# A change to a kernel

A Trainium2 kernel in Tile for eight cores. Each change is traced through the code before it is run; then its result is given, and at the end why.

## The inputs

From the reference program:

~~~python
D_MODEL = 1024
BATCH = 1
SEQ = 256
DEPTH = 2
N_A_LAYERS = DEPTH // 2
N_B_LAYERS = DEPTH - N_A_LAYERS
HEAD_DIM = 64
MIX_WIDTH = D_MODEL
MAIN_WIDTH = 3 * MIX_WIDTH // 4
MEM_WIDTH = MIX_WIDTH // 4
CONV_CH = MAIN_WIDTH
CONV_K = 3
N_FOX_HEADS = MAIN_WIDTH // HEAD_DIM
FOX_WIDTH = N_FOX_HEADS * HEAD_DIM
N_MEM_HEADS = MEM_WIDTH // HEAD_DIM
N_MEM = 256
Q_BLOCK = 128
PEER_HEADS = 8
PEER_NKEYS = 128
PEER_N = PEER_NKEYS * PEER_NKEYS
PEER_DKEY = 256
PEER_HALF = PEER_DKEY // 2
PEER_TOPK = 16
PEER_CHUNK = 128
EPS = 1e-6
kernel_name = "yoco_shortconv_fox_memxattn_peer"
_drawn_inputs = setup_float32
def setup_float32(seed: int = 0) -> dict:
    key = jax.random.key(0)
    ks = jax.random.split(key, 20)
    f32 = jnp.float32
    d = D_MODEL
    def nrm(k, shape, scale):
        return jax.random.normal(k, shape, f32) * scale
    def gain(k, shape):
        return 1.0 + 0.02 * jax.random.normal(k, shape, f32)
    return {
        "x": nrm(ks[0], (BATCH, SEQ, d), 1.0),
        "mem": nrm(ks[1], (BATCH, N_MEM, d), 1.0),
        "g_mix": gain(ks[2], (DEPTH, d)),
        "w_in_a": nrm(ks[3], (N_A_LAYERS, d, 3 * CONV_CH + MEM_WIDTH), d ** -0.5),
        "conv_w": nrm(ks[4], (N_A_LAYERS, CONV_K, CONV_CH), CONV_K ** -0.5),
        "w_in_b": nrm(ks[5], (N_B_LAYERS, d, FOX_WIDTH + MEM_WIDTH), d ** -0.5),
        "w_out": nrm(ks[6], (DEPTH, MIX_WIDTH, d), MIX_WIDTH ** -0.5),
        "g_mem": gain(ks[7], (DEPTH, d)),
        "w_mem_kv": nrm(ks[8], (DEPTH, d, 2 * MEM_WIDTH), d ** -0.5),
        "g_kv": gain(ks[9], (d,)),
        "w_kv": nrm(ks[10], (d, 2 * FOX_WIDTH + N_FOX_HEADS), d ** -0.5),
        "b_f": 2.0 + 0.1 * jax.random.normal(ks[11], (N_FOX_HEADS,), f32),
        "g_ffn": gain(ks[12], (DEPTH, d)),
        "peer_wq": nrm(ks[13], (DEPTH, d, PEER_HEADS * PEER_DKEY), d ** -0.5),
        "peer_keys": nrm(ks[14], (DEPTH, PEER_HEADS, 2, PEER_NKEYS, PEER_HALF), PEER_HALF ** -0.5),
        "peer_u": nrm(ks[15], (DEPTH, PEER_N, d), d ** -0.5),
        "peer_v": nrm(ks[16], (DEPTH, PEER_N, d), PEER_TOPK ** -0.5),
        "g_final": gain(ks[17], (d,)),
    }
def setup_float32(seed=0):
    import zlib
    import numpy as np
    out = dict(_drawn_inputs(seed))
    spreads = {}
    factors = {'g_mem': 7.726, 'g_kv': 5.378, 'b_f': 4.577, 'g_final': 8.255, 'g_ffn': 3.56}
    for name, (base, spread) in spreads.items():
        noise = np.random.default_rng([zlib.crc32(name.encode()), seed]).standard_normal(out[name].shape)
        drawn = base * np.exp(spread * noise) if base else spread * noise
        out[name] = __import__('jax').numpy.asarray(drawn.astype(out[name].dtype))
    for name, factor in factors.items():
        out[name] = (out[name] * factor).astype(out[name].dtype)
    return out
def setup_inputs():
    return {k: jnp.asarray(v).astype(jnp.bfloat16) for k, v in setup_float32(0).items()}
~~~

## The kernel

This version passes the check below. Parts that the changes do not touch are left out, as marked.

~~~python
from concourse import mybir
import concourse.bass as bass
import concourse.dve_ops as dve_ops
from concourse.masks import make_identity
from concourse.kernels.custom_comms import mesh
BF = mybir.dt.bfloat16
F32 = mybir.dt.float32
I32 = mybir.dt.int32
A = mybir.AluOpType
AF = mybir.ActivationFunctionType
AX = mybir.AxisListType
ALL = ("core_a", "core_b", "hbm")
# ... lines 13 to 23 left out
class K:
# ... lines 25 to 27 left out
    def ld(s, out, in_, depth=None):
# ... lines 29 to 31 left out
        if s.gate is not None:
            deps.append(s.gate)
            s.gate = None
# ... lines 35 to 39 left out
        s.loads.append(i)
        return i
    def consts(s):
        nc, cp = s.nc, s.cp
        s.ident = cp.tile([128, 128], BF, name="ident")
        make_identity(nc, s.ident[:])
        s.ones_f = cp.tile([128, 128], F32, name="ones_f")
        nc.vector.memset(s.ones_f[:], 1.0)
        s.one_b = cp.tile([128, 1], BF, name="one_b")
        nc.vector.memset(s.one_b[:], 1.0)
        s.mhalf = cp.tile([128, 2], F32, name="mhalf")
        nc.vector.memset(s.mhalf[:], -0.5)
        s.ident_f = cp.tile([128, 128], F32, name="ident_f")
        nc.vector.tensor_copy(s.ident_f[:], s.ident[:])
        s.wu = cp.tile([128, 256], BF, name="wu")
        nc.vector.memset(s.wu[:], 1.0)
        s.warm(13)
    def warm(s, n, ac=False):
        ps = s.aps() if ac else s.mps()
        for i in range(n):
            s.nc.tensor.matmul(ps[:, 0:256], lhsT=s.wu[:, 0:128], rhs=s.wu[:], start=True, stop=True)
    def consts2(s):
        nc, cp = s.nc, s.cp
        s.io_i = cp.tile([128, 128], I32, name="io_i")
        nc.gpsimd.iota(s.io_i[:], pattern=[[1, 128]], base=0, channel_multiplier=0)
        s.io = cp.tile([128, 128, 8], BF, name="io")
        nc.gpsimd.tensor_copy(s.io[:], s.io_i[:].unsqueeze(2).broadcast_to([128, 128, 8]))
        s.io16 = cp.tile([128, 16], F32, name="io16")
        nc.gpsimd.tensor_copy(s.io16[:], s.io_i[:, 0:16])
        s.code = cp.tile([128, 54], I32, name="code")
# ... lines 70 to 74 left out
    def consts3(s):
        nc, cp = s.nc, s.cp
        s.tri = cp.tile([128, 256], F32, name="tri")
        nc.gpsimd.memset(s.tri[:], 1.0)
        nc.gpsimd.affine_select(out=s.tri[:], in_=s.tri[:], pattern=[[1, 256]],
                                compare_op=A.is_ge, fill=0.0, base=0, channel_multiplier=-1)
        s.caus = cp.tile([128, 128], F32, name="caus")
        nc.gpsimd.memset(s.caus[:], 0.0)
        nc.gpsimd.affine_select(out=s.caus[:], in_=s.caus[:], pattern=[[-1, 128]],
                                compare_op=A.is_ge, fill=-1.0e30, base=0, channel_multiplier=1)
    def tps(s, dt=BF, shape=(128, 1024)):
        return s.pp.tile(list(shape), dt, name="tp", tag="tp", bufs=2)
    def mps(s, shape=(128, 512)):
        return s.pp.tile(list(shape), F32, name="mm", tag="mm", bufs=3)
    def aps(s, shape=(128, 512)):
        return s.pp.tile(list(shape), F32, name="ac", tag="ac", bufs=3)
    def m1(s, shape, name, dt=F32):
        return s.wp.tile(shape, dt, name=name, tag="m1", bufs=9)
# ... lines 93 to 102 left out
    def rstd_of(s, ss, name, n=2):
        nc, wp = s.nc, s.wp
        ms = wp.tile([128, n], F32, name=name + "_ms")
        nc.vector.tensor_scalar(ms[:], ss, 1.0 / 1024, EPS, op0=A.mult, op1=A.add)
# ... lines 107 to 109 left out
    def send_x(s, x, name, stream, gain=None):
# ... lines 111 to 123 left out
        ps = s.mps()
        nc.tensor.matmul(ps[:, 0:1], lhsT=sq[:], rhs=s.one_b[:], start=True, stop=True)
        nc.scalar.copy(pay[:, 128:129], ps[:, 0:1])
        xg = wp.tile([128, 8, 129], F32, name=name + "_xg", tag="xg", bufs=2)
        mesh.tile_mesh_allgather_device(s.tc, xg[:], pay[:], "R p f -> S p R f", replica_groups=G8, stream=stream)
        yield xg
    def recv_x(s, xg, name):
        nc, wp = s.nc, s.wp
        ss = wp.tile([128, 1], F32, name=name + "_ss")
        s.arrived = nc.vector.tensor_reduce(ss[:], xg[:, :, 128:129].rearrange("p r b -> p b r"), axis=AX.X, op=A.add)
# ... lines 134 to 140 left out
    def spread(s, dgs, tp=False):
        ps = s.tps(F32, shape=(128, 256)) if tp else s.mps()
        for b, dg in enumerate(dgs):
            s.nc.tensor.matmul(ps[:, 128 * b:128 * b + 128], lhsT=s.ones_f[:], rhs=dg[:], start=True, stop=True)
        return ps
    def attend(s, units):
        nc, wp = s.nc, s.wp
        st = [dict() for _ in units]
# ... lines 149 to 153 left out
        def s1(i):
# ... lines 155 to 158 left out
            else:
                ls = s.m1([128, 256], "ls")
# ... lines 161 to 175 left out
        def s4(i):
            u, d = units[i], st[i]
            d["pt"] = s.tps(F32, shape=(128, 256))
            for kb in range(u[4] // 128):
                nc.tensor.transpose(d["pt"][:, 128 * kb:128 * kb + 128], d["p"][:, 128 * kb:128 * kb + 128], s.ident_f[:])
        def s5(i):
            u, d = units[i], st[i]
            d["pT"] = s.m1([128, 256], "pT")
            nc.scalar.copy(d["pT"][:, 0:u[4]], d["pt"][:, 0:u[4]])
# ... lines 185 to 197 left out
    def mem_unit(s, l, qT, out, qb):
        return (lambda ps: s.nc.tensor.matmul(ps[:, 0:256], lhsT=qT[:, 128 * qb:128 * qb + 128], rhs=s.mk[l][0:64, :], start=True, stop=True),
# ... lines 200 to 205 left out
    def mem_hi(s, eng=None):
        (eng or s.nc.scalar.copy)(s.whl[:, 0], s.w32[:])
    def mem_w2(s, l, eng):
        eng.tensor_tensor(s.whl[:, 1], s.w32[:], s.whl[:, 0], op=A.subtract)
    def mem_mm(s, l, mid=None):
        nc, whl = s.nc, s.whl
        s.kvp = s.mps()[0:96, 0:256]
        for i in range(16):
            h, k = divmod(i, 8)
            if mid and i == 8:
                mid()
            nc.tensor.matmul(s.kvp, lhsT=whl[:, h, k, :], rhs=s.memT[:, k, :], start=(i == 0), stop=(i == 15))
    def mem_evac(s, l):
        nc, cp = s.nc, s.cp
        s.mk[l] = cp.tile([96, 256], F32, name=f"mk{l}")
        nc.vector.tensor_tensor(s.mk[l][:], s.kvp, s.rbm[0:96, :], op=A.mult)
    def mem_rows(s, l):
        nc, cp = s.nc, s.cp
        s.mv[l] = cp.tile([128, 2, 32], F32, name=f"mv{l}")
        pt = s.tps(F32, shape=(128, 64))
        for b in range(2):
            nc.tensor.transpose(pt[:, 32 * b:32 * b + 32], s.mk[l][64:96, 128 * b:128 * b + 128], s.ident_f[64:96, 64:96])
        nc.scalar.copy(s.mv[l][:].rearrange("p b c -> p (b c)"), pt[:])
    def load_q(s, l):
# ... lines 230 to 232 left out
        ky = wp.tile([128, 2, 128], BF, name="ky", tag="ky", bufs=1)
        s.ld(ky[:], s.ins["peer_keys"][l, 0].rearrange("h n c -> n h c"))
        return wq, ky
    def prep_q(s, ky):
        nc = s.nc
        kT = s.wp.tile([128, 2, 128], BF, name="kyT", tag="kyT", bufs=1)
        pt = s.tps(shape=(128, 256))
        for h in range(2):
            nc.tensor.transpose(pt[:, 128 * h:128 * h + 128], ky[:, h, :], s.ident[:])
        nc.scalar.copy(kT[:].rearrange("p h n -> p (h n)"), pt[:])
        return kT
    def load_u(s, l, lo, hi):
        uv = s.ins["peer_u"][l].rearrange("(c a p) d -> c p a d", p=128, a=2)
        for c in range(lo, hi):
            t = s.up.tile([128, 2, 1024], BF, name=f"un{l}_{c}", tag="uv", bufs=13)
            for a in range(2):
                s.ld(t[:, a], uv[c][:, a], 3)
            s.un[l].append(t)
    def load_v(s, l, lo, hi):
        vv = s.ins["peer_v"][l].rearrange("(c a p) d -> c p a d", p=128, a=2)
        for c in range(lo, hi):
            t = s.up.tile([128, 2, 1024], BF, name=f"v{l}_{c}", tag="uv", bufs=13)
            for a in range(2):
                s.ld(t[:, a], vv[c][:, a], 3)
            s.vt[l].append(t)
    def fill_t(s, l, bank=None):
        nc = s.nc
        e = len(s.uT[l])
        if e == 16:
            return lambda eng: None
        t = s.up.tile([128, 8, 128], BF, name=f"uT{l}_{e}", tag="uT", bufs=16)
        bank = bank or ("tp" if e % 2 else "mm")
        pt = s.tps() if bank == "tp" else s.pp.tile([128, 1024], BF, name="tm", tag=bank, bufs=3)
        for k in range(8):
            nc.tensor.transpose(pt[:, 128 * k:128 * k + 128], s.un[l][e // 2][:, e % 2, 128 * k:128 * k + 128], s.ident[:])
        s.uT[l].append(t)
        return lambda eng: (nc.scalar.copy if eng == "A" or (eng is None and e % 5 >= 3) else nc.vector.tensor_copy)(
            t[:].rearrange("p k e -> p (k e)"), pt[:])
    def fill(s, l, n, eng=None):
        for _ in range(n):
            s.fill_t(l)(eng)
    def peer(s, l, wq, kT, mid, cut):
# ... lines 275 to 279 left out
        pas, Q, r, pq, rb, xh, xl, dgs = ({} for _ in range(8))
# ... lines 281 to 283 left out
        def query(b, h):
            pq[b, h] = s.aps()[:, 0:128]
            for i, (xx, k) in enumerate([(xh[b], k) for k in range(8)] + [(xl[b], k) for k in range(8)]):
                nc.tensor.matmul(pq[b, h], lhsT=wq[:, k, 128 * h:128 * h + 128], rhs=xx[:, k, :],
                                 start=(i == 0), stop=(i == 15))
        def q_evac(b, h):
            qh = s.m1([128, 128], "qh", BF)
            ql = s.m1([128, 128], "ql", BF)
            i = nc.scalar.copy(qh[:], pq[b, h])
            nc.vector.tensor_tensor(ql[:], pq[b, h], qh[:], op=A.subtract)
            Q[b, h] = qh, ql
            return i
# ... lines 296 to 300 left out
        def rows(b):
            sp = s.spread([dgs[b]], True)
            rb[b] = s.m1([128, 128], "rb", BF)
            nc.scalar.copy(rb[b][:], sp[:, 0:128])
# ... lines 305 to 307 left out
        def act(b, lo, hi):
            for e in range(lo, hi):
                while len(uT) <= e:
                    s.fill(l, 1, "A")
                c, j = divmod(e, 4)
                if j == 0:
                    pas[b] = s.aps()
                for k in range(8):
                    nc.tensor.matmul(pas[b][:, 128 * j:128 * j + 128], lhsT=uT[e][:, k, :], rhs=xn[:, k, 128 * b:128 * b + 128],
                                     start=(k == 0), stop=(k == 7))
                if j == 3:
                    nc.scalar.activation(ga[:, 4 * c:4 * c + 4, 128 * b:128 * b + 128],
                                         pas[b][:].rearrange("p (a t) -> p a t", a=4), AF.Gelu)
                s.fill(l, 1, "A")
        H = [dict(), dict()]
        def lists(b):
# ... lines 324 to 338 left out
            for o, a0, na, nb in ((0, 0, 1, 16), (16, 1, 1, 8), (24, 2, 2, 5), (34, 4, 4, 3), (46, 8, 8, 1)):
                nc.vector.tensor_tensor(
                    cd[:, o:o + na * nb].rearrange("p (a c) -> p a c", a=na),
                    v16[:, 0, a0:a0 + na].unsqueeze(2).broadcast_to([128, na, nb]),
                    v16[:, 1, 0:nb].unsqueeze(1).broadcast_to([128, na, nb]), op=A.add)
# ... lines 344 to 359 left out
        def decode(b):
# ... lines 361 to 371 left out
            nc.vector.tensor_scalar(om[:], th[:], -1.0, 1.0, op0=A.mult, op1=A.add)
# ... lines 373 to 377 left out
            with nc.allow_low_precision("indices up to 127 are exact in bf16"):
                nc.vector.tensor_reduce(rt[:, 0:2, :].rearrange("p c k -> p (c k)"), eq[:], axis=AX.X, op=A.add)
            num = wp.tile([128, 16], F32, name="num", tag="num", bufs=2)
            zs = wp.tile([128, 1], F32, name="zs", tag="zs", bufs=2)
            nc.vector.scalar_tensor_tensor(num[:], th[:], 1.0, om[:], op0=A.add, op1=A.mult, accum_out=zs[:])
            nc.vector.reciprocal(zs[:], zs[:])
            nc.vector.tensor_scalar(rt[:, 2, :], num[:], zs[:], None, op0=A.mult)
        def route(b):
            d = H[b]
            ptr = s.tps(shape=(48, 128))
            nc.tensor.transpose(ptr[:], d["rt"][:].rearrange("p c k -> p (c k)"), s.ident[:])
# ... lines 389 to 391 left out
            mesh.tile_mesh_alltoall_device(tc, r3[:], rs3[:], "R (c k) (S t) -> S (R k) c t",
                                           sizes={"c": 3, "k": 16, "t": 16}, replica_groups=G8, stream=b)
            d["r3"] = r3
        def onehots(b):
# ... lines 396 to 398 left out
            for q in range(2):
# ... lines 400 to 405 left out
                d["o"].append((o1, o2))
                first = first or i
            return first
        def gates(b):
# ... lines 410 to 412 left out
            for q in range(4):
                pg = s.mps()
                o1, o2 = d["o"][q // 2]
                for j in range(4):
                    t = 4 * (q % 2) + j
                    nc.tensor.matmul(pg[:, 128 * j:128 * j + 128], lhsT=o2[:, :, t], rhs=o1[:, :, t], start=True, stop=True)
                nc.scalar.copy(gsv[:, :, 4 * q:4 * q + 4], pg[:].rearrange("p (t i) -> p i t", t=4))
# ... lines 420 to 422 left out
        def weight(b, cs=(0, 1)):
            d = H[b]
            if 0 in cs:
                d["w"] = wp.tile([128, 16, 128], BF, name="w", tag="w", bufs=2)
            w = d["w"]
            for c in cs:
# ... lines 429 to 432 left out
        def vmul(b, lo, hi):
            d = H[b]
            if lo == 0:
                d["pv"] = [s.aps(), s.aps()]
            for e, j in ([(e, j) for e in range(lo, hi) for j in range(2)] if hi < 16 else
                         [(e, j) for e in range(lo, 13) for j in range(2)] + [(e, j) for j in range(2) for e in range(13, 16)]):
                nc.tensor.matmul(d["pv"][j][:], lhsT=d["w"][:, e, :], rhs=vt[e // 2][:, e % 2, 512 * j:512 * j + 512],
                                 start=(e == 0), stop=(e == 15))
        def reduce(b):
            d = H[b]
            po = wp.tile([128, 8, 128], BF, name="po", tag="po", bufs=2)
            pf = po[:].rearrange("p s d -> p (s d)")
            nc.vector.tensor_copy(pf[:, 0:512], d["pv"][0][:])
            nc.scalar.copy(pf[:, 512:1024], d["pv"][1][:])
            d["po"] = po
        def scatter(b):
            rs = wp.tile([128, 128], BF, name="rs", tag="rs", bufs=4)
            mesh.tile_mesh_einops_device(tc, rs[:], H[b]["po"][:], reduce="R p S d -> S p d", op=A.add, replica_groups=G8, stream=b)
            return rs
        yield begin, query, q_evac, score, rows, norm, lists, act, tanh
        decode(0)
        norm(1)
        act(0, 4, cut)
        route(0)
        for _ in lists(1):
            pass
        act(0, cut, 16)
        tanh(1)
        onehots(0)
        act(1, 0, 2)
        gates(0)
        decode(1)
        act(1, 2, 9)
        route(1)
        weight(0, (0,))
        onehots(1)
        weight(0, (1,))
# ... lines 470 to 485 stand in the diff
        next(m, None)
    def send_y(s, yp, yg, b):
        mesh.tile_mesh_allgather_device(s.tc, yg[b][:].rearrange("p r h f -> p r (h f)"), yp[:, b].rearrange("p h f -> p (h f)"),
                                        "R p f -> S p R f", replica_groups=G8, stream=b)
    def out_proj(s, yg, wo, b):
        ps = s.mps()
        for i in range(16):
            h, r = divmod(i, 8)
            s.nc.tensor.matmul(ps[:, 0:128], lhsT=wo[:, r, :], rhs=yg[b][:, r, h, :], start=(i == 0), stop=(i == 15))
        return ps
    def run(s):
        nc, tc, ins = s.nc, s.tc, s.ins
        E = mybir.EngineType
        with (tc.manual_schedule(engines={E.PE, E.Activation, E.DVE, E.Pool, E.SP}), tc.sbuf_pool(name="cp", bufs=1) as s.cp, tc.sbuf_pool(name="wp", bufs=1) as s.wp,
              tc.sbuf_pool(name="up", bufs=1) as s.up, tc.psum_pool(name="pp", bufs=1) as s.pp):
            cp, wp = s.cp, s.wp
            s.gate, s.depth = None, 20
            s.un, s.vt, s.uT = [[], []], [[], []], [[], []]
            s.mk, s.mv, s.wm = [None] * 2, [None] * 2, [None] * 2
            nc.scalar.preload_act_table(AF.Exp)
            gm_ = wp.tile([16, 128], BF, name="gmix")
            s.ld(gm_[:], ins["g_mix"].rearrange("l (k p) -> (l k) p", p=128))
            x = wp.tile([128, 2, 1024], BF, name="x", tag="gs", bufs=2)
            xv = ins["x"][0].rearrange("(b p) d -> p b d", p=128)
            for j in range(2):
                s.ld(x[:, :, 512 * j:512 * j + 512], xv[:, :, 512 * j:512 * j + 512])
# ... lines 512 to 536 left out
            cw = wp.tile([3, 96], BF, name="cw")
            s.ld(cw[:], ins["conv_w"][0][:, bass.ds(pid * 96, 96)], 4)
            gro = wp.tile([3, 128], BF, name="gro")
            s.ld(gro[0:2, :], ins["g_ffn"][:, bass.ds(pid * 128, 128)], 5)
            s.ld(gro[2:3, :], ins["g_final"][:].unsqueeze(0)[:, bass.ds(pid * 128, 128)], 6)
            xs = wp.tile([128, 2, 128], BF, name="xs")
            s.ld(xs[:], ins["x"][0].rearrange("(b p) d -> p b d", p=128)[:, :, bass.ds(pid * 128, 128)], 6)
            s.load_u(0, 0, 3)
            wo = [wp.tile([128, 8, 128], BF, name=f"wo{l}", tag="wo", bufs=1) for l in range(1)]
            s.ld(wo[0][0:96], ins["w_out"][0, 0:768].rearrange("(r c) d -> c r d", c=96))
            s.ld(wo[0][96:128], ins["w_out"][0, 768:1024].rearrange("(r c) d -> c r d", c=32))
            wq, ky = s.load_q(0)
            s.load_u(0, 3, 4)
# ... lines 550 to 552 left out
            s.gT = cp.tile([128, 64], F32, name="gT")
            pt = s.pp.tile([128, 16], BF, name="tm", tag="mm", bufs=3)
            nc.tensor.transpose(pt[:], gm_[:], s.ident[0:16, 0:16])
            nc.vector.tensor_copy(s.gT[:, 0:16], pt[:])
# ... lines 557 to 559 left out
            for k in range(8):
                if k % 2 == 0:
                    pts.append(s.tps(shape=(128, 512)) if k % 4 else s.pp.tile([128, 512], BF, name="tm", tag="ac", bufs=3))
                for b in range(2):
                    nc.tensor.transpose(pts[-1][:, 256 * (k % 2) + 128 * b:256 * (k % 2) + 128 * b + 128],
                                        x[:, b, 128 * k:128 * k + 128], s.ident[:])
            for k in (0, 2, 1, 3, 4, 6, 5, 7):
                o = pts[k // 2][:, 256 * (k % 2):256 * (k % 2) + 256]
                gc = s.gT[:, k:k + 1]
                nc.scalar.mul(xh0[:, k, :], o, gc)
                nc.vector.scalar_tensor_tensor(xl0[:, k, :], o, gc, xh0[:, k, :], op0=A.mult, op1=A.subtract)
            def proj0(o, j, cn, lo=0, hi=16):
                for i in range(lo, hi):
                    h, k = (i // 4) % 2, 4 * (i // 8) + i % 4
                    nc.tensor.matmul(o, lhsT=wa[k // 4][:, k % 4, 128 * j:128 * j + cn], rhs=(xl0 if h else xh0)[:, k, :],
                                     start=(i == 0), stop=(i == 15))
# ... lines 576 to 579 left out
            pt = s.pp.tile([128, 48], BF, name="tm", tag="mm", bufs=3)
            nc.tensor.transpose(pt[:], gr_[:], s.ident[0:48, 0:48])
            nc.vector.tensor_copy(s.gT[:, 16:64], pt[:])
            pu = [s.aps()[0:cn, 0:256] for cn in (128, 128, 96)]
            for j in range(3):
                proj0(pu[j], j, (128, 128, 96)[j], 0, 8)
# ... lines 586 to 595 left out
            for k in range(0, 8, 4):
                pt = s.pp.tile([128, 1024], BF, name="tm", tag="mm", bufs=3)
                for j in range(4):
                    for b in range(2):
                        nc.tensor.transpose(pt[:, 256 * j + 128 * b:256 * j + 128 * b + 128],
                                            mem[:, b, 128 * (k + j):128 * (k + j) + 128], s.ident[:])
                (nc.vector.tensor_copy if k else nc.scalar.copy)(s.memT[:, k:k + 4, :].rearrange("p k t -> p (k t)"), pt[:])
            s.mem_hi()
            r0 = s.rstd_of(ssx[:], "x0")
            s.mem_w2(0, nc.vector)
            dgx = [s.diag(r0[:, b:b + 1]) for b in range(2)]
            ss_mem(1)
            rm = s.rm = s.rstd_of(ssm[:], "m0")
            dgm = [s.diag(rm[:, b:b + 1]) for b in range(2)]
            for j in range(2):
                proj0(pu[j], j, 128, 8, 16)
            psx = s.spread(dgx, True)
            rb = s.m1([128, 256], "rb")
            nc.scalar.copy(rb[:], psx[:, 0:256])
            rb2 = s.m1([128, 256], "rb2")
            nc.gpsimd.tensor_tensor(rb2[:], rb[:], rb[:], op=A.mult)
            s.consts2()
            rbm = s.rbm = wp.tile([128, 256], F32, name="rbm")
            def mem_rb():
                psm = s.spread(dgm)
                nc.scalar.copy(rbm[:], psm[:, 0:256])
            s.mem_mm(0, mem_rb)
# ... lines 623 to 655 stand in the diff
                nc.tensor.transpose(pt[:, 128 * b:128 * b + 128], xs[:, b, :], s.ident[:])
            next(gm)
            nc.vector.scalar_tensor_tensor(cv[:], pc[:, 0:256], cwT[:, 0:1], cv[:], op0=A.mult, op1=A.add)
            bs = s.m1([96, 256], "bs")
            nc.vector.tensor_tensor(bs[:], pu[2][0:96], rb[0:96, :], op=A.mult)
            y0 = s.m1([96, 256], "y0")
            nc.vector.tensor_tensor(y0[:], cv[:], bs[:], op=A.mult)
# ... lines 663 to 672 stand in the diff
                s.send_y(yp, yg, b)
            put_y(0)
            for _ in gm:
# ... lines 676 to 681 stand in the diff
            xm = wp.tile([128, 256], F32, name="xm0")
# ... lines 683 to 689 stand in the diff
                xg = next(g)
                return lambda: s.recv_x(xg, f"{name}{b}")
            kts = [s.prep_q(ky)]
            s.fill(0, 3)
            rx0 = mix_half(0, yg, wo[0], xo, xm, gown[:, 0:1], lambda: s.fill(0, 1, "D"), "xm0")
            rx1 = mix_half(1, yg, wo[0], xo, xm, gown[:, 0:1], lambda: s.fill(0, 1, "D"), "xm0")
            nc.scalar.preload_act_table(AF.Gelu)
            s.mem_mm(1)
            s.fill(0, 2, "A")
            wb = wp.tile([128, 8, 418], BF, name="wb", tag="wb", bufs=1)
# ... lines 700 to 705 stand in the diff
                load_wb()
                load_l1()
                s.depth = None
            def load_wb():
                kvv = ins["w_kv"].rearrange("(k p) c -> p k c", p=128)
                hA = hp * 192 + sp * 128
                hB = hp * 192 + 64
                s.ld(wb[:, :, 0:64], kvv[:, :, bass.ds(within(hA, 704), 64)])
                s.ld(wb[:, :, 64:128], kvv[:, :, bass.ds(within(hB, 704), 64)])
                s.ld(wb[:, :, 128:192], kvv[:, :, bass.ds(within(hA + 768, 1472), 64)])
                s.ld(wb[:, :, 192:224], kvv[:, :, bass.ds(within(hB + 768 + sp * 32, 1504), 32)])
                s.ld(wb[:, :, 224:225], kvv[:, :, bass.ds(within(hp * 3 + sp * 2 + 1536, 1547), 1)])
                s.ld(wb[:, :, 225:226], kvv[:, :, bass.ds(within(hp * 3 + 1537, 1547), 1)])
                bv = ins["w_in_b"][0].rearrange("(k p) c -> p k c", p=128)
                s.ld(wb[:, :, 226:290], bv[:, :, bass.ds(within(hA, 704), 64)])
                s.ld(wb[:, :, 290:354], bv[:, :, bass.ds(within(hB, 704), 64)])
                s.ld(wb[:, :, 354:418], bv[:, :, bass.ds(within(hp * 64 + 768, 960), 64)])
                s.ld(bf_[:, 0:1], ins["b_f"][:].unsqueeze(0)[:, bass.ds(within(hp * 3 + sp * 2, 11), 1)].broadcast_to([128, 1]))
                s.ld(bf_[:, 1:2], ins["b_f"][:].unsqueeze(0)[:, bass.ds(within(hp * 3 + 1, 11), 1)].broadcast_to([128, 1]))
                s.ld(gfin[:], ins["g_final"][:].unsqueeze(0)[:, bass.ds(pid * 128, 128)].broadcast_to([128, 128]))
            def load_l1():
                s.q1 = s.load_q(1)
                wo.append(wp.tile([128, 8, 128], BF, name="wo1", tag="wo", bufs=1))
                wr = ins["w_out"][1, 0:768].rearrange("(p s c) d -> c p s d", s=2, c=96)
                wov = wo[1][:].rearrange("c (p s) d -> c p s d", s=2)
                s.ld(wov[0:96, :, 0, :], wr[:, :, 0, :])
# ... lines 732 to 738 stand in the diff
                pt = s.tps(shape=(128, 128))
                nc.tensor.transpose(pt[:], rs[:], s.ident[:])
                cs = slice(128 * b, 128 * b + 128)
                nc.vector.tensor_tensor(x1[:, cs], xm[:, cs], pt[:], op=A.add)
                g = s.send_x(x1[:, cs], f"x1{b}", b)
                next(g)
                return g
            def fold_hi(lo, hi):
                for k in range(lo, hi):
                    for c, g in ((slice(0, 226), 48 + k), (slice(226, 418), 8 + k)):
                        nc.scalar.mul(s.wbh[:, k, c], wb[:, k, c], s.gT[:, g:g + 1])
            def fold_lo(lo, hi):
                for k in range(lo, hi):
                    for c, g in ((slice(0, 226), 48 + k), (slice(226, 418), 8 + k)):
                        nc.vector.scalar_tensor_tensor(wbl[k // 4][:, k % 4, c], wb[:, k, c], s.gT[:, g:g + 1], s.wbh[:, k, c], op0=A.mult, op1=A.subtract)
            def mid0(rs0):
                wbl.extend(wp.tile([128, 4, 418], BF, name=f"wbl{i}", tag="gr", bufs=2) for i in range(2))
                s.wbh = wp.tile([128, 8, 418], BF, name="wbh", tag="ga", bufs=1)
                fold_hi(0, 5)
                fold_lo(0, 4)
                g = add_x1(0, rs0)
                fold_hi(5, 6)
                yield
# ... lines 762 to 768 stand in the diff
                yield
            def load_v1():
                s.load_v(1, 0, 8)
            def peer_start(P, rx0, rx1, mid=None, mid2=None):
# ... lines 773 to 798 stand in the diff
                    for h in range(2):
                        query(1, h)
                        q_evac(1, h)
                    rows(1)
                    score(1)
                    mid2()
                else:
                    begin(1, rx1())
                    for h in range(2):
                        query(1, h)
                        q_evac(1, h)
                    s.mem_rows(1)
                    next(L)
                    tanh(0)
                    act(0, 0, 4)
# ... lines 814 to 819 stand in the diff
            next(P, None)
            wq, ky = s.q1
            kT = wp.tile([128, 256], F32, name="kT")
            qT = wp.tile([128, 256], F32, name="qT")
            qm1 = wp.tile([64, 256], F32, name="qm1")
            vS = wp.tile([128, 2, 96], F32, name="vS")
            mk = wp.tile([128, 2, 384], F32, name="fmask", tag="wb", bufs=1)
            lbs = {}
            def project(b, x, hook):
                xh, xl, r = x
                cs = slice(128 * b, 128 * b + 128)
                terms = ([(s.wbh[:, k], xh[:, k, :]) for k in range(8)] + [(wbl[k // 4][:, k % 4], xh[:, k, :]) for k in range(8)]
                         + [(s.wbh[:, k], xl[:, k, :]) for k in range(8)])
                def proj(c0, cn, i):
                    o = s.aps()[0:cn, 0:128]
                    for j, (ww, xx) in enumerate(terms):
                        if j == 12:
                            hook(i)
                        nc.tensor.matmul(o, lhsT=ww[:, c0:c0 + cn], rhs=xx, start=(j == 0), stop=(j == 23))
                    return o
                dg = s.diag(r[:])
                pv = s.aps()
                for i, (ww, xx) in enumerate(terms):
                    if i == 12:
                        hook(0)
                    nc.tensor.matmul(pv[:, 0:98], lhsT=xx, rhs=ww[:, 128:226], start=(i == 0), stop=(i == 23))
                hook(1)
                zf = wp.tile([128, 2], F32, name="zf", tag="zf", bufs=2)
                zn = wp.tile([128, 2], F32, name="zn", tag="zn", bufs=2)
                lgf = wp.tile([128, 2], F32, name="lgf", tag="lgf", bufs=2)
                nc.vector.scalar_tensor_tensor(zf[:], pv[:, 96:98], r[:], bf_[:], op0=A.mult, op1=A.add)
                nc.vector.scalar_tensor_tensor(zn[:], zf[:], -1.0, zf[:], op0=A.mult, op1=A.min)
                nc.scalar.activation(zn[:], zn[:], AF.Exp)
                nc.scalar.activation(zn[:], zn[:], AF.Ln, bias=1.0)
                nc.scalar.mul(vS[:, b, :], pv[:, 0:96], r[:])
                rb = s.m1([128, 128], "rb")
                def row():
                    sp_ = s.spread([dg])
                    nc.scalar.copy(rb[:], sp_[:, 0:128])
                if b:
                    row()
                pqm = proj(354, 64, 2)
                if not b:
                    row()
                nc.vector.scalar_tensor_tensor(lgf[:], zf[:], 0.0, zn[:], op0=A.min, op1=A.subtract)
                for h in range(2):
                    lb = lbs[h, b] = wp.tile([128, 128], F32, name="lb", tag="lb", bufs=6)
                    nc.vector.tensor_scalar(lb[:], s.ones_f[:], lgf[:, h:h + 1], None, op0=A.mult)
# ... lines 868 to 875 stand in the diff
                    if b:
                        nc.tensor.matmul(pcm[:, 0:128], lhsT=lbs[h, 0][:], rhs=s.tri[:, 128:256], start=False, stop=True)
                    nc.vector.scalar_tensor_tensor(mk[:, h, 256 * b:256 * b + 128], pcm[:, 0:128], -1.0, s.caus[:], op0=A.mult, op1=A.add)
                    if b == 0:
                        nc.scalar.mul(mk[:, h, 128:256], pcm[:, 0:128], -1.0)
                pqf = proj(226, 128, 6)
                nc.vector.tensor_tensor(qT[:, cs], pqf, rb[:], op=A.mult)
                hook(7)
            def fox(h, qb):
                kl = 128 + 128 * qb
                c0, cn = (0, 64) if h == 0 else (64, 32)
                return (lambda ps: nc.tensor.matmul(ps[:, 0:kl], lhsT=qT[64 * h:64 * h + 64, 128 * qb:128 * qb + 128],
                                                    rhs=kT[64 * h:64 * h + 64, 0:kl], start=True, stop=True),
                        mk[:, h, 0:128] if qb == 0 else mk[:, h, 128:384], lambda kb: vS[:, kb, c0:c0 + cn],
                        lambda: out(qb)[c0:c0 + cn, 0:128], kl)
            yp = wp.tile([128, 2, 2, 128], BF, name="yp", tag="yp", bufs=1)
            psy = {}
            def out(b):
                if b not in psy:
                    psy[b] = s.aps() if b else s.tps(F32, shape=(128, 128))
                return psy[b]
            def put_y1(b):
                nc.scalar.copy(yp[:, b, 0, :], psy[b][:, 0:128])
                nc.vector.tensor_tensor(yp[:, b, 1, :], psy[b][:, 0:128], yp[:, b, 0, :], op=A.subtract)
                s.send_y(yp, yg, b)
            def mem_att(b):
                return s.attend([s.mem_unit(1, qm1[:], lambda: out(b)[96:128, 0:128], b)])
            def fox_att(b):
                return s.attend([fox(0, b), fox(1, b)])
            S = {}
            def steps(g, n=1):
                for _ in range(n):
                    next(g, None)
            def hook0(i):
                if i == 4:
                    S["m"] = mem_att(0)
# ... lines 912 to 926 stand in the diff
                    put_y1(0)
                    S["m"] = mem_att(1)
                    steps(S["m"], 2)
                if i == 5:
                    steps(S["m"], 2)
                if i in (6, 7):
                    steps(S["m"])
                if i == 7:
                    steps(S["m"])
# ... lines 936 to 969 stand in the diff
                for b in range(2):
                    nc.tensor.transpose(pt[:, 128 * b:128 * b + 128], xm1[:, 128 * b:128 * b + 128], s.ident_f[:])
                nc.scalar.copy(xm1r[:], pt[:])
            P = s.peer(1, wq, kts[1], lambda rs0: mid1(rs0), 8)
            peer_start(P, lambda: s.recv_x(xg0, "xm10"), None, mix1, mid2)
            def send(b, rs):
                x2 = s.m1([128, 128], "x2")
                nc.vector.tensor_tensor(x2[:], xm1r[:, 128 * b:128 * b + 128], rs[:], op=A.add)
                pay = wp.tile([128, 65], F32, name="fpay", tag="fpay", bufs=2)
                sq = wp.tile([128, 128], BF, name="fsq", tag="sq", bufs=2)
                nc.scalar.activation(sq[:], x2[:], AF.Square, accum_out=pay[:, 64:65])
                nc.vector.tensor_tensor(pay[:].bitcast(BF)[:, 0:128], x2[:], gfin[:], op=A.mult)
                xg = wp.tile([128, 8, 65], F32, name="fxg", tag="oh", bufs=4)
                mesh.tile_mesh_allgather_device(tc, xg[:], pay[:], "R p f -> S p R f", replica_groups=G8, stream=b)
                return xg
            def finish(b, xg):
                ss = wp.tile([128, 1], F32, name="fss", tag="fss", bufs=2)
                nc.vector.tensor_reduce(ss[:], xg[:, :, 64:65].rearrange("p r b -> p b r"), axis=AX.X, op=A.add)
                r = s.rstd_of(ss[:], f"f{b}", 1)
                ob = wp.tile([128, 8, 128], BF, name="ob", tag="po", bufs=2)
                xb = xg[:].rearrange("p r f -> p (r f)").bitcast(BF).rearrange("p (r f) -> p r f", r=8)
                for j in range(2):
                    nc.vector.tensor_scalar(ob[:, 4 * j:4 * j + 4, :], xb[:, 4 * j:4 * j + 4, 0:128], r[:], None, op0=A.mult)
                    (nc.scalar if j else nc.sync).dma_start(out=s.outs[0][0, 128 * b:128 * b + 128, 512 * j:512 * j + 512],
                                                            in_=ob[:, 4 * j:4 * j + 4, :].rearrange("p r f -> p (r f)"))
            def mid1(rs0):
                xg = send(0, rs0)
# ... lines 997 to 1000 left out
            rs1 = next(P)
# ... lines 1002 to 1004 left out
~~~

## The check

Each version is built for the chip and then run in the instruction-level simulator with its race detector on. The run must end, and the outputs must be finite and agree with the reference within bounds. A version can fail by a data race, a semaphore race, a deadlock, NaN or inf, wrong values, a read of memory that it has not written, or a refusal by the build. The simulator fills memory that was never written with NaN and refuses most reads of bytes that still belong to an earlier tile. Tile gives a tile its slot at its first write; tiles of one tag take their slots in the order in which the code first writes them, while other ready work may be reordered; a deadlock over slots is found when the kernel is built.

## Change 1, to the kernel above

~~~diff
--- before.py
+++ after.py
@@ -470,16 +470,18 @@
         act(1, 9, 16)
         vmul(0, 0, 5)
         gates(1)
+        if l == 0:
+            nc.scalar.preload_act_table_set("natural_log_exp_and_others")
         vmul(0, 5, 16)
         weight(1)
         reduce(0)
         rs0 = scatter(0)
         m = mid(rs0)
-        vmul(1, 0, 8)
+        vmul(1, 0, 6)
         next(m)
-        vmul(1, 8, 11)
+        vmul(1, 6, 9)
         next(m)
-        vmul(1, 11, 16)
+        vmul(1, 9, 16)
         reduce(1)
         next(m)
         yield scatter(1)
@@ -623,33 +625,32 @@
             qm = s.m1([64, 256], "qm0")
             for j in range(2):
                 nc.vector.scalar_tensor_tensor(qm[32 * j:32 * j + 32, :], pu[j][96:128, :], 0.125, rb[96:128, :], op0=A.mult, op1=A.mult)
-            s.mem_evac(0)
-            cwT = cp.tile([96, 3], F32, name="cwT")
-            pt = s.tps(shape=(96, 4))
-            nc.tensor.transpose(pt[:, 0:3], cw[:], s.ident[0:3, 0:3])
-            nc.scalar.copy(cwT[:], pt[:, 0:3])
-            s.mem_rows(0)
             us = s.m1([96, 256], "us")
             nc.vector.tensor_tensor(us[:], pu[0][0:96], rb2[0:96, :], op=A.mult)
             pc = s.m1([96, 258], "pc")
             nc.vector.memset(pc[:, 0:2], 0.0)
             nc.vector.tensor_tensor(pc[:, 2:258], us[:], pu[1][0:96], op=A.mult)
-            proj0(pu[2], 2, 96, 8, 11)
+            cwT = cp.tile([96, 3], F32, name="cwT")
+            pt = s.tps(shape=(96, 4))
+            nc.tensor.transpose(pt[:, 0:3], cw[:], s.ident[0:3, 0:3])
+            nc.scalar.copy(cwT[:], pt[:, 0:3])
+            cv = s.m1([96, 256], "cv")
+            nc.scalar.mul(cv[:], pc[:, 2:258], cwT[:, 2:3])
+            s.mem_evac(0)
+            proj0(pu[2], 2, 96, 8, 12)
             psy = [s.mps(), s.tps(F32, shape=(128, 128))]
             gm = s.attend([s.mem_unit(0, qm[:], lambda b=qb: psy[b][96:128, 0:128], qb) for qb in range(2)])
             next(gm)
             next(gm)
-            proj0(pu[2], 2, 96, 11, 16)
-            s.warm(6, True)
-            cv = s.m1([96, 256], "cv")
-            nc.scalar.mul(cv[:], pc[:, 2:258], cwT[:, 2:3])
+            s.mem_rows(0)
+            proj0(pu[2], 2, 96, 12, 16)
+            s.warm(4, True)
             next(gm)
             nc.vector.scalar_tensor_tensor(cv[:], pc[:, 1:257], cwT[:, 1:2], cv[:], op0=A.mult, op1=A.add)
             next(gm)
             gown = cp.tile([128, 3], F32, name="gown")
-            pt = s.pp.tile([128, 4], BF, name="tm", tag="ac", bufs=3)
-            nc.tensor.transpose(pt[:, 0:3], gro[:], s.ident[0:3, 0:3])
-            nc.scalar.copy(gown[:], pt[:, 0:3])
+            pg = s.pp.tile([128, 4], BF, name="tm", tag="ac", bufs=3)
+            nc.tensor.transpose(pg[:, 0:3], gro[:], s.ident[0:3, 0:3])
             xo = wp.tile([128, 256], F32, name="xo")
             pt = s.pp.tile([128, 256], BF, name="tm", tag="ac", bufs=3)
             for b in range(2):
@@ -663,10 +664,10 @@
             yp = wp.tile([128, 2, 2, 128], BF, name="yp", tag="yp", bufs=1)
             yg = [wp.tile([128, 8, 2, 128], BF, name=f"yg{b}", tag="xg", bufs=2) for b in range(2)]
             y0v = y0[:].rearrange("c (b t) -> c b t", b=2)
+            next(gm)
+            next(gm)
             nc.scalar.copy(yp[0:96, :, 0, :], y0v)
             nc.vector.tensor_tensor(yp[0:96, :, 1, :], y0v, yp[0:96, :, 0, :], op=A.subtract)
-            next(gm)
-            next(gm)
             def put_y(b):
                 nc.scalar.copy(yp[96:128, b, 0, :], psy[b][96:128, 0:128])
                 nc.vector.tensor_tensor(yp[96:128, b, 1, :], psy[b][96:128, 0:128], yp[96:128, b, 0, :], op=A.subtract)
@@ -676,6 +677,7 @@
                 pass
             put_y(1)
             nc.scalar.copy(xo[:], pt[:])
+            nc.scalar.copy(gown[:], pg[:, 0:3])
             s.mem_w(1)
             s.mem_hi(nc.gpsimd.tensor_copy)
             s.mem_w2(1, nc.gpsimd)
@@ -683,7 +685,7 @@
             def mix_half(b, yg, wo, x_in, x_out, gain, fill, name):
                 cs = slice(128 * b, 128 * b + 128)
                 ps = s.out_proj(yg, wo, b)
-                nc.vector.tensor_tensor(x_out[:, cs], ps[:, 0:128], x_in[:, cs], op=A.add)
+                s.x_add = nc.vector.tensor_tensor(x_out[:, cs], ps[:, 0:128], x_in[:, cs], op=A.add)
                 g = s.send_x(x_out[:, cs], f"{name}{b}", b, gain)
                 next(g)
                 fill()
@@ -700,6 +702,7 @@
             bf_ = wp.tile([128, 2], BF, name="bf_")
             gfin = wp.tile([128, 128], BF, name="gfin")
             def loads0():
+                s.gate = s.x_add
                 s.load_u(0, 4, 8)
                 s.load_v(0, 0, 8)
                 s.depth = 4
@@ -732,7 +735,7 @@
                 s.ld(wov[0:64, :, 1, :], wr[32:96, :, 1, :])
                 s.ld(wov[64:96, :, 1, :], wr[0:32, :, 1, :])
                 s.ld(wo[1][96:128], ins["w_out"][1, 768:1024].rearrange("(r c) d -> c r d", c=32))
-                s.load_u(1, 0, 5)
+                s.load_u(1, 0, 4)
             wbl = []
             x1 = wp.tile([128, 256], F32, name="x1")
             def add_x1(b, rs):
@@ -762,7 +765,6 @@
                 xg = next(g)
                 fold_lo(4, 6)
                 fold_hi(6, 8)
-                nc.scalar.preload_act_table_set("natural_log_exp_and_others")
                 fold_lo(6, 8)
                 yield
                 s.x10 = s.recv_x(xg, "x10")
@@ -773,26 +775,22 @@
                 begin, query, q_evac, score, rows, norm, lists, act, tanh = next(P)
                 begin(0, rx0())
                 query(0, 0)
-                s.gate = q_evac(0, 0)
+                i = q_evac(0, 0)
                 if mid:
+                    s.gate = i
                     load_v1()
                 else:
-                    loads0()
                     s.mem_evac(1)
-                def q01():
-                    query(0, 1)
-                    q_evac(0, 1)
-                if mid:
-                    rx1 = mid(q01)
-                else:
-                    q01()
+                query(0, 1)
+                q_evac(0, 1)
                 rows(0)
                 score(0)
                 norm(0)
                 L = lists(0)
                 next(L)
                 if mid:
-                    act(0, 0, 4)
+                    rx1 = mid(act)
+                    act(0, 1, 4)
                     next(L)
                     tanh(0)
                     begin(1, rx1())
@@ -814,6 +812,7 @@
                     rows(1)
                     score(1)
                     s.consts3()
+            loads0()
             P = s.peer(0, wq, kts[0], mid0, 6)
             peer_start(P, rx0, rx1)
             rs1 = next(P)
@@ -868,8 +867,8 @@
                 nc.vector.scalar_tensor_tensor(qm1[:, cs], pqm, 0.125, rb[0:64, :], op0=A.mult, op1=A.mult)
                 hook(3)
                 pk = proj(0, 128, 4)
+                hook(5)
                 nc.vector.scalar_tensor_tensor(kT[:, cs], pk, 0.125, rb[:], op0=A.mult, op1=A.mult)
-                hook(5)
                 for h in range(2):
                     pcm = s.mps()
                     nc.tensor.matmul(pcm[:, 0:128], lhsT=lbs[h, b][:], rhs=s.tri[:, 0:128], start=True, stop=(b == 0))
@@ -912,15 +911,15 @@
                     steps(S["m"])
                     S["g"] = add_x1(1, rs1)
                 if i == 5:
+                    steps(S["m"], 2)
                     S["xg"] = next(S["g"])
-                    steps(S["m"], 2)
                 if i == 6:
                     steps(S["m"])
                 if i == 7:
                     steps(S["m"])
             def hook1(i):
                 if i == 0:
-                    steps(S["m"], 2)
+                    steps(S["m"])
                 if i in (1, 2, 3, 4):
                     steps(S["f"])
                 if i == 4:
@@ -936,34 +935,33 @@
             project(0, s.x10, hook0)
             S["f"] = fox_att(0)
             late = s.fill_t(1)
+            steps(S["m"])
             steps(S["f"], 3)
-            late("A")
             x11 = s.recv_x(S["xg"], "x11")
             steps(S["f"])
+            late("A")
             s.gate = s.arrived
-            s.load_u(1, 5, 8)
+            s.load_u(1, 4, 8)
             yg = [wp.tile([128, 8, 2, 128], BF, name=f"yg{b}", tag="xg", bufs=2) for b in range(2)]
             project(1, x11, hook1)
             xm1 = wp.tile([128, 256], F32, name="xm1")
             fb = fox_att(1)
+            ps = s.out_proj(yg, wo[1], 0)
+            nc.vector.tensor_tensor(xm1[:, 0:128], ps[:, 0:128], x1[:, 0:128], op=A.add)
             steps(fb, 2)
-            ps = s.out_proj(yg, wo[1], 0)
-            late = [s.fill_t(1, "ac") for _ in range(1)]
-            steps(fb, 3)
-            nc.vector.tensor_tensor(xm1[:, 0:128], ps[:, 0:128], x1[:, 0:128], op=A.add)
-            steps(fb)
             g = s.send_x(xm1[:, 0:128], "xm10", 0, gown[:, 1:2])
             next(g)
+            late = s.fill_t(1, "ac")
+            steps(fb)
             xg0 = next(g)
             steps(fb, 2)
+            kts.append(s.prep_q(ky))
+            steps(fb, 2)
             put_y1(1)
-            nc.scalar.preload_act_table(AF.Gelu)
-            for f in late:
-                f("D")
-            kts.append(s.prep_q(ky))
-            s.fill(1, 3)
-            def mix1(fill):
-                return mix_half(1, yg, wo[1], x1, xm1, gown[:, 1:2], fill, "xm1")
+            late("D")
+            def mix1(act):
+                nc.scalar.preload_act_table(AF.Gelu)
+                return mix_half(1, yg, wo[1], x1, xm1, gown[:, 1:2], lambda: act(0, 0, 1), "xm1")
             xm1r = wp.tile([128, 256], F32, name="xm1r", tag="wm", bufs=1)
             def mid2():
                 pt = s.tps(F32, shape=(128, 256))
~~~

### Trace

1. Hunks in order.
 - `peer` tail: a table-set preload after `gates(1)`; `vmul(1,…)` is cut at 6 and 9 (tag `ac`).
 - Layer 0 mixer: `us`, `pc`, `cwT`, `cv` move up (tag `m1`, 9 buffers); `mem_evac(0)` and `mem_rows(0)` move down (tags `mm`, `tp`); the `proj0` cut becomes 12; `warm` becomes 4; the gown transpose gets its own name `pg` (tag `ac`).
 - The `yp` copies follow two `next(gm)`; the `gown` copy follows the `xo` copy.
 - `mix_half` stores `s.x_add`; `loads0` takes it as its gate.
 - `load_u(1, 0, 4)` replaces `(1, 0, 5)` (tag `uv`, 13 buffers).
 - `mid0` loses the preload.
 - `peer_start` drops `q01`, calls `mid(act)` later, and `loads0()` moves ahead of `P`.
 - `hook(5)` precedes the `kT` evacuation; the order inside `hook0(5)` swaps.
 - The `S["m"]` steps are redistributed; `late("A")` moves; `load_u(1, 4, 8)`.
 - The `fb` steps, `late`, `prep_q`, the Gelu preload and `mix1` are rearranged.

2. `vmul` ranges. Trips for block 1 are e = 0..5, 6..8, then lo=9, hi=16. The last takes `range(lo, 13)` = 9..12 for both j, then 13..15 per j. Each j sees e = 0..15 once, with `start=(e == 0)` and `stop=(e == 15)`. Closed.

3. The preload in `peer`. Does a Gelu follow it in layer 0? `act(1, 9, 16)` is the last `act` and comes before it. What follows shows copies, and `weight` is partly left out. The next printed ones are Square in `send_x` and Exp, Ln in `project`. The Trainium skill's activation page puts exp and ln together in `natural_log_exp_and_others`, with cheap fillers in every set. Nothing wrong is shown here.

4. The convolution. `us` reads `pu[0]` and `rb2`, both written above. `pc[:, 0:2]` is zeroed and 2..257 written before `nc.scalar.mul(cv[:], pc[:, 2:258], cwT[:, 2:3])`; `cwT` is copied the line before. The other two taps still follow. The `proj0` ranges 8..11 and 12..15 join 0..7 with one start and one stop. Closed.

5. `mem_evac(0)` and `mem_rows(0)`. `mk[0]` is read by the score matmul `rhs=s.mk[l][0:64, :]`, and `mem_evac(0)` precedes the first `next(gm)`. No `mm` tile is taken between `mem_mm` and the evacuation in the printed lines. `mem_rows(0)` comes after two steps; `mv` is needed only by the value product at the end of the unit. The tuple lines naming `mv` are left out; the parallel `fox` tuple defers that operand with `lambda kb:`.

6. `pg` and `ac`. At its first write `pu[0]` and `pu[1]` have been read by `qm`, `us` and `pc`, and the warm tile has no reader, so slots are available. Live afterwards: `pu[2]` (until `bs`), `pg`, `pt`: three of three, with no printed `aps()` before the `xo` and `gown` copies. `pt` is not rebound in `run` between. `gown` is read first in `mix_half`, after its copy. Closed.

7. `yp`. `put_y(0)` follows the copy of rows 0:96 and the subtraction, so `send_y` reads written bytes. `y0` stays in `m1` two steps longer; the printed live tiles stay below nine.

8. `loads0()`. `s.x_add` is set by both `mix_half` calls; the second is the gate. It is an instruction earlier in the program that waits for none of these loads. All names (`load_wb`, `load_l1`, `gfin`) are defined by then. `uv` tiles in order: 8 of `un0`, 8 of `v0`, 4 of `un1`; 20 against 13 needs seven `un0` releases, which the fills in layer 0's `act` give. `wq` of layer 1 waits for layer 0's queries; these do not need the waiting loads. Closed.

9. Layer 1 fills. Before the second peer: `fill_t(1)` gives e=0 and `fill_t(1, "ac")` e=1. `act(0, 0, 1)` reads `uT[0]` and fills e=2; `act(0, 1, 4)` continues the same `pas[0]`, since j=1..3 do not reallocate. `un[1]` holds 8 tiles after `load_u(1, 4, 8)`. `late("D")` comes after its transposes and before that `act`. Closed.

10. `hook(5)` before `kT`. `pk` stays in one `ac` slot during the hook. `hook0(5)` and `hook1(5)` only step the memory attention and take the gather; the value products that first write `out(b)` come later. No cycle is shown.

11. How many `next` calls does `attend` need? Its stages run to s6 or thereabouts: `s1`, `s4`, `s5` are printed, five lines stand before `s1`, and the driver is left out. The callers fix the count. Single unit, old: `S["m"]` block 0 gets 1+2+1+1 = 5 in `hook0`, 2 in `hook1(0)`: 7. Block 1 gets 2+2+1+1+1 = 7. Two units, old: `S["f"]` gets 3+1+4 = 8 before `put_y1(0)`; `fb` gets 2+3+1+2 = 8 before `put_y1(1)`. `gm` gets 2+1+1+1+2 = 7, then `put_y(0)` for unit 0 alone, then `for _ in gm` drains before `put_y(1)`. All this fits seven stages with the second unit one step behind: unit 0 ends at step 7, unit 1 at step 8.

12. New counts. `S["m"]` block 0: 1+2+1+1, then 1 after `fox_att(0)`, then 1 in `hook1(0)`: 7. `S["f"]`: 3+1+4 = 8. Both keep their numbers.
 `fb`: `steps(fb, 2)`, `steps(fb)`, `steps(fb, 2)`, `steps(fb, 2)` = 2+1+2+2 = 7. One is missing. `fb` is not stepped or drained anywhere later in the printed code.

13. What is lost. `fox_att(1)` is `[fox(0, 1), fox(1, 1)]`. The eighth step would hold unit 1's last stage, the value product into `out(qb)[c0:c0 + cn, 0:128]` with c0=64, cn=32. After seven steps `psy[1]` has rows 0:64 (h=0) and 96:128 (memory), while rows 64:96 are never written. Then `put_y1(1)` runs `nc.scalar.copy(yp[:, b, 0, :], psy[b][:, 0:128])` over all 128 partitions. `psy[1]` is an `ac` tile, and that bank was used by earlier tiles such as `pv` and the `proj` outputs. The read therefore meets bytes this tile never wrote.

14. Could the old eighth step be slack? A six-stage generator would finish two units in seven, but then `for _ in gm` after seven steps would drain nothing and `put_y(0)` could have come one step earlier. The omitted driver leaves this possible but unlikely.

15. Weighing. Slots, loads, table sets and matmul groups close on the printed lines. The one fault is the short `fb` count: the second forget head's product for block 1 is never issued before `put_y1(1)`. This holds on every schedule, because the instructions are not in the program. The forecast is a refused read of PSUM rows 64:96 of `psy[1]`, which are unwritten or still another tile's.

Verdict before the run: it reads memory that it has not written, or goes out of bounds (chance of passing: 17 in 100).

### Result

The version read memory that it had not written, or went out of bounds.

~~~text
concourse.bass_interp.WorkerFailure: Worker process crashed during simulation: 1 (exit code 1), 2 (exit code 1), 3 (exit code 1), 4 (exit code 1), 5 (exit code 1), 6 (exit code 1), 7 (exit code 1), 8 (exit code 1)
Worker 1 raised RuntimeError: Attempt to read data for psum tensor ac_1991 (id: 108) accessed memory that's potentially conflicting with
- ac_1671 (line 90, id: 85)
(The other workers' errors are in this exception's `raised`, and on stderr.)
~~~

## Trying a fix

Steps 12 and 13 found this. `ac_1991` fits `psy[1]`, read by `put_y1(1)`; `ac_1671`, also from line 90, is the slot's earlier tile. The repair must supply the eighth `fb` step before that read. After `prep_q` it leaves every earlier step in place; other counts hold.

~~~diff
--- before.py
+++ after.py
@@ -957,5 +957,5 @@
             steps(fb, 2)
             kts.append(s.prep_q(ky))
-            steps(fb, 2)
+            steps(fb, 3)
             put_y1(1)
             late("D")
~~~

`fb` now gets 2+1+2+3 = 8 steps, so the second head's product should write rows 64:96 of `psy[1]` before `put_y1(1)` reads them. The product goes into a tile that already has its slot, so a new slot deadlock is unlikely. The main risk is a fault in the second peer that the crash hid, such as in the moved `act(0, 0, 1)` or the Gelu preload; the traced counts there close. Chance of passing: 88 in 100.

The patched version passed the check.

The run confirms the count: the patched version passes the whole check with 8 steps. It was not run on a chip. The patch cures the fault and gives up no part of the change. The message ties line 90 to `ac_1671` alone; for `ac_1991` it follows from `psy[1]` being `s.aps()`. The rows and the eighth step's product rest on the left-out body of `attend`.

## Why change 1 failed

The rule comes from the stated check: most reads of bytes that still belong to an earlier tile are refused, as this copy's was. Before the change, the 2+3+1+2 calls on `fb` completed both units before `put_y1(1)` copied all 128 partitions, and for rows 0:96 this hand-kept count alone protected the copy.

A chip would be harmed too (not run): the product is absent from the program, and the Trainium skill's PSUM page says data persist in PSUM. Stale values would go through `yp` and `send_y` into `out_proj`.

The trace in hindsight. The forecast was right. Step 12 decided it, and its recount holds.

False: step 3, "The next printed ones are Square in `send_x`": the body of `send_x` that would hold it is left out, and `AF.Square` is printed only in `send`. False in part: step 8, seven `un0` releases "which the fills in layer 0's `act` give": 3+1+1+2 = 7 fills precede the peer, freeing three tiles; `act` must free the other four. False in part: step 1 gives `cwT` the tag `m1` and moves it up with `us` and `pc`; it is a `cp` tile, its PSUM tile has tag `tp`, and it now stands after `us` and `pc`, which it preceded before. A slip in step 4: the line just before the `cv` product is `cv = s.m1([96, 256], "cv")`; the copy of `cwT` stands one line earlier, so the order claimed still holds.

Steps 5, 7, 10, 11, 13 and 14 rested in part on the left-out body of `attend`; step 8's `wq` wait on left-out lines of `load_q`. The two runs settle step 14: the eighth step was not slack, since the patched version, which restores it and changes nothing else, passes.

To carry over. When a change redistributes hand-placed `next` or `steps` calls over a generator, add up the calls per generator before its consumer, old against new; a missing last step can leave rows of the consumer's tile unwritten.
